# A change to a kernel

A Trainium2 kernel in raw Bass for eight cores. Each change is traced through the code before it is run; then its result is given, and at the end why.

## The inputs

From the reference program:

~~~python
D_MODEL = 2048
BATCH = 32
SEQ = 256
DEPTH = 1
DEC_BATCH = 8
DEC_SEQ = 1024
PAST_LEN = 256
GRID_W = 64
HEAD_DIM = 128
N_HEADS_TOTAL = D_MODEL // HEAD_DIM
N_HEADS_A = N_HEADS_TOTAL // 2
N_HEADS_B = N_HEADS_TOTAL - N_HEADS_A
N_KV_B = max(1, N_HEADS_B // 4)
MIX_WIDTH = N_HEADS_TOTAL * HEAD_DIM
WIN_H = 8
WIN_W = 16
D_FF = 5632
ROPE_THETA = 10000.0
EPS = 1e-6
Q_BLOCK = 128
NEG_INF = -1e30
A_WIDTH = N_HEADS_A * HEAD_DIM
B_Q_WIDTH = N_HEADS_B * HEAD_DIM
B_KV_WIDTH = N_KV_B * HEAD_DIM
IN_COLS = 3 * A_WIDTH + B_Q_WIDTH + 2 * B_KV_WIDTH
kernel_name = "hybrid_natten_gqa_dit_step"
def setup_inputs(seed: int = 0) -> dict:
    key = jax.random.key(seed)
    ks = jax.random.split(key, 24)
    f32 = jnp.float32
    nrm = lambda k, s, sc: jax.random.normal(k, s, f32) * sc
    return {
        "x_prompt": nrm(ks[0], (BATCH, SEQ, D_MODEL), 1.0),
        "x_sample": nrm(ks[1], (DEC_BATCH, DEC_SEQ, D_MODEL), 1.0),
        "c": nrm(ks[2], (DEC_BATCH, D_MODEL), 1.0),
        "cache_a_k": nrm(ks[3], (DEC_BATCH, DEPTH, N_HEADS_A, PAST_LEN, HEAD_DIM), 1.0),
        "cache_a_v": nrm(ks[4], (DEC_BATCH, DEPTH, N_HEADS_A, PAST_LEN, HEAD_DIM), 1.0),
        "cache_b_k": nrm(ks[5], (DEC_BATCH, DEPTH, N_KV_B, PAST_LEN, HEAD_DIM), 1.0),
        "cache_b_v": nrm(ks[6], (DEC_BATCH, DEPTH, N_KV_B, PAST_LEN, HEAD_DIM), 1.0),
        "c_ctx": nrm(ks[7], (D_MODEL,), 1.0),
        "w_mod": nrm(ks[8], (DEPTH, D_MODEL, 6 * D_MODEL), D_MODEL ** -0.5),
        "b_mod": nrm(ks[9], (DEPTH, 6 * D_MODEL), 0.01),
        "g_attn_pre": 1.0 + nrm(ks[10], (DEPTH, D_MODEL), 0.01),
        "g_attn_post": 1.0 + nrm(ks[11], (DEPTH, D_MODEL), 0.01),
        "g_ffn_pre": 1.0 + nrm(ks[12], (DEPTH, D_MODEL), 0.01),
        "g_ffn_post": 1.0 + nrm(ks[13], (DEPTH, D_MODEL), 0.01),
        "w_in": nrm(ks[14], (DEPTH, D_MODEL, IN_COLS), D_MODEL ** -0.5),
        "rpb": nrm(ks[15], (DEPTH, N_HEADS_A, 2 * WIN_H - 1, 2 * WIN_W - 1), 0.1),
        "g_qnorm": 1.0 + nrm(ks[16], (DEPTH, HEAD_DIM), 0.01),
        "g_knorm": 1.0 + nrm(ks[17], (DEPTH, HEAD_DIM), 0.01),
        "w_out": nrm(ks[18], (DEPTH, MIX_WIDTH, D_MODEL), MIX_WIDTH ** -0.5),
        "w_up": nrm(ks[19], (DEPTH, D_MODEL, 2 * D_FF), D_MODEL ** -0.5),
        "conv_w": nrm(ks[20], (DEPTH, 3, 2 * D_FF), 3 ** -0.5),
        "conv_b": nrm(ks[21], (DEPTH, 2 * D_FF), 0.01),
        "w_down": nrm(ks[22], (DEPTH, D_FF, D_MODEL), D_FF ** -0.5),
    }
~~~

## The kernel

This version passes the check below. Parts that the changes do not touch are left out, as marked.

~~~python
import numpy as np
from contextlib import ExitStack
import concourse.bass as bass
import concourse.mybir as mybir
from concourse.bass_utils import run_bass_kernel_spmd
F32 = mybir.dt.float32
BF16 = mybir.dt.bfloat16
AF = mybir.ActivationFunctionType
ALU = mybir.AluOpType
AX = mybir.AxisListType
D = 2048
T = 1024
# ... lines 13 to 22 left out
IN_COL = {"qA0": 0, "qA1": 512, "kA0": 1024, "kA1": 1536, "vA0": 2048, "vA1": 2560, "qB0": 3072, "qB1": 3584, "kvB": 4096}
ORDER_IN = ("qA0", "kA0", "vA0", "kvB", "qB0", "qB1", "kA1", "vA1", "qA1")
# ... lines 25 to 56 left out
    def wait_ge(self, sem, value):
        return self
# ... lines 59 to 66 left out
    def wait_ge(self, name, sem, value):
        if self.seen.get(name, 0) < value:
            self.e.wait_ge(sem, value)
            self.seen[name] = value
class Side:
    def __init__(self, gen, total):
# ... lines 73 to 75 left out
        self.live = True
    def step(self):
        try:
            self.t += next(self.gen)
        except StopIteration:
            self.live = False
        return self.live
    def finish(self):
        while self.step():
            pass
def corun(main, main_total, side, share=1.0):
    t = 0.0
    t0 = side.t
    want = (side.total - side.t) * share / main_total
    for c in main:
        t += c
        while side.live and side.t - t0 < t * want:
            if not side.step():
                break
# ... lines 95 to 104 left out
class Plan:
# ... lines 106 to 117 left out
    def add(self, *step):
        self.steps.append(step)
    def bank(self, banks, by):
        before = []
# ... lines 122 to 137 left out
    def later(self, delay, fn):
        while len(self.queue) < delay:
# ... lines 140 to 145 left out
    def flush(self, banks):
        n = 0
        while self.queue:
            n += 1
            self.tick(banks[n % len(banks)])
    def drain(self, side, banks):
        n = 0
        while side.live or self.queue:
            for _ in range(3):
                side.live and side.step()
# ... lines 156 to 160 left out
    def w_pump(self):
        while self.w_next < len(self.w):
# ... lines 163 to 178 left out
def slots():
    n = 0
    while True:
# ... lines 182 to 184 left out
MODS = {"qA0": (), "kA0": (), "vA0": (), "kvB": ((2, 0), (2, 1), (2, 2)), "qB0": ((2, 3), (3, 0)), "qB1": ((3, 1), (3, 2)),
        "kA1": ((3, 3), (4, 0)), "vA1": ((4, 1), (4, 2), (4, 3)), "qA1": ()}
B_STEPS = {0: [(h, s, 0) for h in range(8) for s in range(4)], 1: [(h, qb, c) for h in range(8) for qb in range(2) for c in range(10)]}
def plan_weights(p):
    s0, s1, s2 = W_AT
    first = [("c", 1, 0, s0), ("qA0", s1), ("c", 1, 1, s2), ("c", 1, 2, WX_AT), ("c", 1, 3, E_AT), ("kA0", s0), ("c", 0, 0, s2), ("c", 0, 1, WX_AT),
             ("c", 0, 2, E_AT), ("c", 0, 3, s2), ("vA0", WX_AT), ("kvB", s2), (2, 0), (2, 1), ("qB0", s0), (2, 2), ("qB1", s2), (2, 3),
             (3, 0), (3, 1), ("kA1", s0), (3, 2), (3, 3), ("vA1", s2), (4, 0), (4, 1), ("qA1", s0), (4, 2), (4, 3)]
    slot = slots()
    for g in GROUPS:
# ... lines 195 to 203 left out
        else:
            for nm in ORDER_IN:
                p.w_add("in%d%s" % (g, nm), "in", nm, 16, next(slot))
            homes = (next(slot), next(slot), next(slot), WX_AT)
        for j in (0, 1, 3, 2):
            p.w_add("out%d_%d" % (g, j), "out", j, 16, homes[j], ("X%d" % g,) if j == 3 else ())
        for qd in range(4):
            for c0, ncz in EG:
                head = qd == 0 and c0 == 0
                p.w_add("up%d_%d_%d" % (g, qd, c0), "up", (11 * qd + c0, ncz), 16, E_AT if head else next(slot), ("X%d" % g,) if head else ())
            for j in range(4):
                end = g == GROUPS[1] and qd == 3 and j == 3
                p.w_add("dn%d_%d_%d" % (g, qd, j), "dn", (qd, j), 11, H_AT if end else next(slot), ("HL",) if end else ())
                if g == GROUPS[0] and (qd, j) in M5:
                    e = (5, M5[qd, j])
                    p.w_add("m%d_%d" % e, "mod", e, 16, next(slot))
def plan_steps():
# ... lines 221 to 275 left out
    for k, nm in enumerate(("kA0", "qA0")):
# ... lines 277 to 285 left out
    for k, nm in enumerate(("kA0", "qA0")):
# ... lines 287 to 313 left out
    def dense_in(g, nm, dbanks, tbanks=None, mods=()):
        mods = list(mods)
        nmods = len(mods)
        turned = nm[:2] == "qA" or (nm[:2] == "kA" and g == 1)
        def nbank():
            dcnt[0] += 1
            return dbanks[dcnt[0] % len(dbanks)]
        for i in range(NT):
            b = nbank()
            key = (g, nm, i)
            if not turned:
                icnt[0] += 1
            ic = icnt[0]
            out = "q_out" if turned or (g, nm) == (1, "vA1") else "in_out"
            u = p.bank((b,), ((out, key),))
            for part in range(8):
                p.add("in_mm", key, b, part, turned, u)
                if part == 3:
                    p.tick(tbanks[ic % len(tbanks)] if tbanks is not None else dbanks[(dcnt[0] + 1) % len(dbanks)])
                if part < 7:
                    yield 0.4375
            if turned:
                p.add("turned_out", key, b)
            else:
                evict_tok(g, nm, i, b, ic)
            p.tick(None)
            yield 0.4375
            while mods and i + 1 >= 8 * (nmods - len(mods) + 1) // nmods:
                v, cq = mods.pop(0)
                mod_block(v, cq, nbank())
        p.w_done("in%d%s" % (g, nm), ("in_full", (g, nm, 7)))
        yield 0.1
# ... lines 346 to 355 left out
        before = p.turn(("stg", g), k3, key)
# ... lines 357 to 388 left out
                key = units[j]
                who = ("a_pt_a", "a_pt_d")[g and half and j % 2]
                p.add("a_t", key, j, who, p.bank((4,), ((who, key),)), units[j - 2] if j >= 2 else None)
                yield 0.45 if g else 0.25
            if i < n:
                key = units[i]
                assert ready(key[2])
                s0 = 2 * (i % 2)
                u = p.bank((s0, s0 + 1) if g else (s0,), (("a_e", key),))
                p.add("a_s", key, i, s0, u, p.newstat(6))
                yield 0.6 if g else 0.25
            if 0 <= i - 1 < n:
                p.add("a_p", units[i - 1], i - 1)
            if 0 <= i - 4:
                j = i - 4
                key = units[j]
                s = key[3]
                of = 4 if g else 2
                if s % of == 0:
                    o_use[0] = p.bank((5,), (("ot_A", key[:3] + (s // of,)),))
                p.add("a_o", key, j, ("a_pt_a", "a_pt_d")[g and half and j % 2], o_use[0], s % of == of - 1)
                yield 0.45 if g else 0.25
    def attn_B(g, sbanks, ozb):
        steps = B_STEPS[g]
        per = 10 if g else 1
        ns = len(steps)
        use = [()]
        lag = 3
        for i in range(ns + 2 + lag):
            if i < ns:
                h, s, c = steps[i]
                b = sbanks[i % len(sbanks)]
                p.add("b_s", g, i, h, s, c, b, p.bank((b,), (("b_e", (g, i)),)))
                yield 0.22
            if 0 <= i - 2 - lag and steps[i - 2 - lag][2] == per - 1:
                h, s, c = steps[i - 2 - lag]
                u = (i - 2 - lag) // per
                p.add("b_T", g, h, s, ozb[u % len(ozb)][0], u)
                yield 0.22
            if 0 <= i - 2 < ns:
                h, s, c = steps[i - 2]
                u = (i - 2) // per
                ob, zb = ozb[u % len(ozb)]
                if c == 0:
                    use[0] = p.bank((ob, zb) if g else (ob,), (("ot_B", (g, u)),))
                p.add("b_o", g, i - 2, h, s, c, ob, zb, use[0], u, p.newstat(4) if c == per - 1 else -1)
                yield 0.22
    def final(g):
        for t in (7, 4, 5, 6, 0, 1, 2, 3):
            p.add("fin_rs", g, t, p.newstat(3))
            yield 1.0
            p.add("fin", g, t, 1)
            yield 1.0
    for g in GROUPS:
        first = g == GROUPS[0]
        mods = MODS if first else {nm: () for nm in ORDER_IN}
        if first:
            p.add("mod_begin", 2, 140)
        else:
            sF = Side(final(GROUPS[0]), 10.0)
        for k, nm in enumerate(("qA0", "kA0", "vA0")):
            if first and k < 2:
                continue
            gen = dense_in(g, nm, (4, 5, 6, 7), (0, 1), mods[nm])
            if first:
                for _ in gen:
                    pass
                p.add("taps", p.bank((1,), (("taps", 0),)))
                for fn in go_on:
                    fn()
                p.add("bias_mask", 0)
            else:
                corun(gen, 28.5, sF, 1.0 / (3 - k))
        while not first and sF.t < 10.0:
            sF.step()
        p.flush((0, 1))
        if first:
            p.add("mod_begin", 3, OT_AT + 14)
        sA = Side(attn_A(g, 0, lambda h: True), 32 * 1.5 + 4 if g else 12.0)
        if not first:
# ... lines 469 to 474 stand in the diff
        if g:
            cgo = cache_A(g, 1, 194, 7)
            p.add("bias_load", 1)
            sB = Side(attn_B(g, (0, 1), ((2, 3), (4, 5))), 74.0)
# ... lines 479 to 485 stand in the diff
        sB.finish()
        p.flush((6, 7))
        p.also["out%d_3" % g] = (("b_pv", (g, len(B_STEPS[g]) - 1)),)
        p.also["up%d_0_0" % g] = p.also["out%d_3" % g] + ((("roped", (1, "qB1", 7)),) + tuple(("mr%d" % j, 2) for j in range(4)) if g else
                                                          tuple(("st%d" % k, p.ring[("stg", 0), k]) for k in range(3)))
        p.mark("X%d" % g)
        qdone = [0]
        sA = Side(attn_A(g, 1, lambda h, qdone=qdone: qdone[0] > h), 52.0 if g else 12.0)
        n = 0
        for c in dense_in(g, "qA1", (6, 7), None, mods["qA1"]):
            n += 1
            qdone[0] = n // 16
            lim = qdone[0] * (12.0 if g else 2.6) * 0.9
            k = 0
            while sA.live and sA.t < lim - (3.2 if g else 1.5) and k < 2:
                sA.step()
                k += 1
        qdone[0] = 99
        p.flush((6, 7))
        st0 = p.newstat(4)
        for j in range(2):
            p.add("o_begin", g, j, 6 + j, p.bank((6 + j,), (("o_g", (g, 0, j)),)))
        early = [(j, k) for ks in (range(0, 6), range(6, 8)) for j in range(2) for k in ks]
        n = 0
        while sA.live:
            sA.step()
            n += 1
            if n > 3 and n % 2 == 0 and early:
                p.add("o_part", g, 0, *early.pop(0))
        for jk in early:
            p.add("o_part", g, 0, *jk)
        p.add("gate_load", 0, g, 184)
        p.add("o_load", g, 0)
        p.add("o_load", g, 1)
        obn = 0
        for t in range(NT):
            st = p.newstat(4) if t else st0
            for j in range(4):
                if t or j > 1:
                    b = obn % 5
                    obn += 1
                    u = p.bank((b,), (("o_g", (g, t, j)),))
                    p.add("o_mm", g, t, j, b, u, st)
                else:
                    b = 6 + j
                if j == 2 and 0 < t < NT - 1:
                    p.add("o_load", g, t + 1)
                p.add("o_out", g, t, j, b, st)
                if t == NT - 1:
                    p.w_done("out%d_%d" % (g, j), ("o_full", (g, t, j)))
                if j == 2 and t > 1:
                    raw("o", g, t - 2, 6, 7)
            p.add("o_chain", g, t, st, p.newstat(6))
            if t == 5:
                modulate(g, 2, 0, 512)
        raw("o", g, 6, 6, 7)
        ecnt = 0
        side = None
        gates = {}
        for qd in range(4):
            for c0, ncz in EG:
                nm = "up%d_%d_%d" % (g, qd, c0)
                i0 = 11 * qd + c0
                if qd == 0 and c0 == 0:
                    use = {}
                    for ci in range(2):
                        for hf in (1, 0):
                            pb = 4 * ci + 2 * hf
                            use[ci, hf] = p.bank((pb,), (("conv", (g, i0 + ci, hf)),))
                            p.add("up_mm", g, i0 + ci, ci, hf, (0,), pb, use[ci, hf], nm)
                        if ci == 0:
                            modulate(g, 2, 512, 896)
                    p.add("put_mod", g, p.bank((5,), (("pm_a", g),)), p.bank((7,), (("pm_d", g),)))
                    for ci in range(2):
                        for hf in (1, 0):
                            pb = 4 * ci + 2 * hf
                            u = p.bank((pb + 1,), (("conv", (g, i0 + ci, hf)),))
                            p.add("up_mm", g, i0 + ci, ci, hf, (1,), pb, u, nm)
                            p.add("conv", g, i0 + ci, hf, pb, ci, None)
                        p.add("gate", g, i0 + ci, ci)
# ... lines 566 to 597 left out
            def down(t, j, b, u, k0, k1):
                p.add("dn_mm", g, qd, j, t, b, u, k0, k1)
# ... lines 600 to 612 left out
            for n, (j, t) in enumerate(seq):
# ... lines 614 to 620 left out
                if first or not last:
                    if side is not None and n % 3 == 1:
                        side.step()
# ... lines 624 to 641 left out
def build_program(stop_after=None):
# ... lines 643 to 679 left out
    with ExitStack() as es:
# ... lines 681 to 785 left out
        def to(name, key):
            sem = SHARED.get(name, name)
            return sem, sems.get(sem), at(sem, (name, key))
# ... lines 789 to 793 left out
        def tensor_engine(e):
# ... lines 795 to 936 left out
            def a_ready(key):
# ... lines 938 to 943 left out
                elif g == 1:
                    q.wait_ge(*to("q_out", (1, "qA1", 2 * h + s // 4)))
                    q.wait_ge(*to("q_out", (1, "kA1", 7)))
# ... lines 947 to 953 left out
            def a_s(key, i, s0, u, st):
# ... lines 955 to 959 left out
                if g == 0:
# ... lines 961 to 963 left out
                    m.then_inc(*by("a_full", key))
# ... lines 965 to 975 left out
                e.matmul(out=sc[:, nk:nk + 256], lhsT=lhs, rhs=kA[:, h, 0:256], start=True, stop=True).then_inc(*by("a_full", key))
# ... lines 977 to 1104 left out
            def dn_mm(g, qd, j, t, b, u, k0, k1):
# ... lines 1106 to 1111 left out
                q.wait_ge(*to("gate", (g, 11 * qd + k1 - 1)))
                for k in range(k0, k1):
                    m = e.matmul(out=bank(b), lhsT=gT[:, k, t * 128:(t + 1) * 128], rhs=W[:, k, :], start=k == 0, stop=k == 10)
                if k1 == 11:
# ... lines 1116 to 1123 left out
        def scalar_engine(e):
# ... lines 1125 to 1165 left out
            def fix(nm, tb, u, st):
# ... lines 1167 to 1169 left out
                for hh in range(4):
                    q.wait_ge(*to("kf_d", 2 * hh))
                    q.wait_ge(*to("kf_a", 2 * hh + 1))
                    if hh == 3:
                        q.wait_ge(*to("k_fix", 0))
                    e.activation(out=kA[:, hh, 256:1280], in_=kf[hh], func=AF.Identity, bias=stat(st + 4 + hh), scale=1.0).then_inc(*by("k_fix", hh))
# ... lines 1176 to 1326 left out
        def vector_engine(e):
# ... lines 1328 to 1391 left out
                q.wait_ge(*to("shT0", 0))
                e.tensor_copy(out=shT[:, :, 0:2].rearrange("p c r -> p r c"), in_=modcols[:, 1, :, :]).then_inc(*by("shT", 0))
            def modulate(g, vi, t0, t1, eng):
                if eng != "dve":
                    return
                of = "n1" if vi == 0 else "o"
                for t in range(t0 // 128, t1 // 128):
                    q.wait_ge(*to("hT_a", (of, g, t)))
                    q.wait_ge(*to("hT_d", (of, g, t)))
                q.wait_ge(*(to("modcols", (0, 3)) if vi == 0 else to("mb_cols", 3)))
                if vi:
                    q.wait_ge(*to("mb_cols", 4))
                for c in range(16):
                    i = e.tensor_scalar(out=hT[:, c, t0:t1], in0=hT[:, c, t0:t1], scalar1=modcols[:, vi, g, c:c + 1],
                                        scalar2=modcols[:, vi + 1, g, c:c + 1], op0=ALU.mult, op1=ALU.add)
                i.then_inc(*by("mod_d", (g, vi, t0)))
            def fix_part(nm, b):
                q.wait_ge(*to("fx_full", nm))
                e.tensor_copy(out=mf(FIX_AT[nm], 512), in_=bank(b)).then_inc(*by("fx_part", nm))
            def fix(nm, tb, u, st):
                g = GROUPS[0]
                sums = bank(tb).rearrange("p (k j r) -> p r k j", k=4, j=4)[:, 0:2, :, :]
                q.wait_ge(*to("fx_t", nm))
                e.tensor_reduce(out=stat(st, 8).rearrange("p (r h) -> p r h", r=2), in_=sums, axis=AX.X, op=ALU.add).then_inc(*by("fx_sum", nm))
                if nm == "kA0":
                    return
                q.wait_ge(*to("fx_sum", nm))
                q.wait_ge(*to("k_fix", 3))
                for hh in range(4):
                    q.wait_ge(*to("qf_d", 2 * hh))
                    q.wait_ge(*to("qf_a", 2 * hh + 1))
                    e.tensor_scalar(out=qA[:, hh, :].rearrange("p (r q) -> p r q", q=64), in0=qf[hh].rearrange("p (r q) -> p r q", q=64)[:, :, ::-1],
                                    scalar1=stat(st + 4 * g + hh), scalar2=SCALE, op0=ALU.add, op1=ALU.mult).then_inc(*by("q_fix", hh))
            def taps_T(u):
                q.wait_ge(*to("taps_t", 0))
                e.tensor_copy(out=taps[:, :, :], in_=PS[:, 512:512 + 352].rearrange("p (j c) -> p j c", j=4)).then_inc(*by("taps", 0))
            def cb(a, nat, b, u, kn, st):
                q.wait_ge(*to("cb_n", 0))
                e.tensor_reduce(out=stat(st), in_=stat(kn, 4), axis=AX.X, op=ALU.max).then_inc(*by("cb_mx", 0))
                q.wait_ge(*to("cb_mx", 0))
                e.tensor_copy(out=mf(nat + 1, 128), in_=stat(st).to_broadcast([128, 128])).then_inc(*by("cb_wide", 0))
                q.wait_ge(*to("cb_wt", 0))
                e.tensor_reduce(out=stat(st + 1), in_=bank(b)[:, 0:128], axis=AX.X, op=ALU.max).then_inc(*by("cb_max", 0))
                q.wait_ge(*to("cb_ex", 0))
                e.tensor_scalar(out=stat(st + 1), in0=stat(st + 1), scalar1=negB[:, 2:3], scalar2=-1.0, op0=ALU.mult, op1=ALU.mult).then_inc(*by("cb_nb", 0))
                q.wait_ge(*to("cb_nb", 0))
                q.wait_ge(*to("negB", 0))
                e.tensor_tensor(out=negB[:, 1:2], in0=stat(st + 1), in1=negB[:, 0:1], op=ALU.min).then_inc(*by("negB", 1))
            def bias_mask(half):
                q.wait_ge(*to("tb", half))
                q.wait_ge(*to("mask_in", 0))
                e.tensor_tensor(out=TB3, in0=TB3, in1=maskb[:, :].unsqueeze(1).to_broadcast([128, 64, 64]), op=ALU.add).then_inc(*by("bm_a", half))
                q.wait_ge(*to("bm_a", half))
                e.tensor_copy(out=TM[:, :, :, :], in_=TB[:, :, 3:13, :]).then_inc(*by("bm_b", half))
                q.wait_ge(*to("bm_b", half))
                e.memset(ap=TM[0:64, :, 8:10, :], constant=NEG)
                e.memset(ap=TM[64:128, :, 0:1, :], constant=NEG)
                e.memset(ap=TM[64:128, :, 9:10, :], constant=NEG).then_inc(*by("bmask", half))
            def mod_block(v, cq, b, u):
                mv, gg = mf(MOD_AT[v], 512), mf(MOD_AT[v] + 2, 512)
                q.wait_ge(*to("mb_full", (v, cq)))
                if cq == 0:
                    q.wait_ge(*to("bm", v))
                else:
                    q.wait_ge(*to("mb_sum", (v, cq - 1)))
                e.tensor_tensor(out=mv, in0=bank(b), in1=mv, op=ALU.add).then_inc(*by("mb_sum", (v, cq)))
                if cq == 3:
                    q.wait_ge(*to("mb_sum", (v, 3)))
                    if v in GSEL:
                        q.wait_ge(*to("gm", v))
                    if v == 4:
                        e.scalar_tensor_tensor(out=mv, in0=mv, scalar=1.0, in1=gg, op0=ALU.add, op1=ALU.mult).then_inc(*by("mb_fin", v))
                    elif v in (2, 5):
                        e.tensor_tensor(out=mv, in0=mv, in1=gg, op=ALU.mult).then_inc(*by("mb_fin", v))
            def mod_cols(v, tb, u):
                q.wait_ge(*to("mb_t", v))
                src = bank(tb).rearrange("p (k j r) -> p r j k", k=4, j=4)[:, 0:2, :, :]
                e.tensor_copy(out=modcols[:, MODCOL[v], :, :].rearrange("p g (j k) -> p g j k", j=4), in_=src).then_inc(*by("mb_cols", v))
            def turned_out(key, b):
                g, nm, i = key
# ... lines 1472 to 1477 stand in the diff
                                    in0=bank(b).rearrange("p (r q) -> p r q", q=64)[:, :, ::-1], scalar1=SCALE, scalar2=None,
                                    op0=ALU.mult).then_inc(*by("q_out", key))
                else:
                    e.tensor_scalar(out=qA[:, hh, tb * 512:(tb + 1) * 512], in0=bank(b), scalar1=SCALE, scalar2=None,
                                    op0=ALU.mult).then_inc(*by("q_out", key))
            def v_out(key, b):
                g, nm, t = key
                if nm == "vA1":
                    q.wait_ge(*to("in_full", key))
                    e.tensor_copy(out=vA[:, 2 + t, :, :], in_=bank(b).rearrange("p (h d) -> p h d", h=4)).then_inc(*by("q_out", key))
            def tok_out(key, b, stg, tmp, before, k3):
                g, nm, t = key
                q.wait_ge(*to("in_out", key))
                if tmp is None:
                    e.tensor_copy(out=vA[:, 2 + t, :, :], in_=mf(stg, 512).rearrange("p (h d) -> p h d", h=4)).then_inc(*by("tok_done", key))
                else:
                    if tmp[1] is not None:
                        q.wait_ge(*to("heads_t", tmp[1]))
                    e.tensor_copy(out=mb(tmp[0], 512), in_=mf(stg, 512)).then_inc(*by("tok_done", key))
            def norm_out(key, b, stg, sq, sq_before, before, k3, nh):
                if nh == 2:
                    if key[0] == 0:
                        q.wait_ge(*to("yo2", (1, 6, 0)))
                        q.wait_ge(*to("yo3", (1, 7, 0)))
                    q.wait_ge(*to("in_out", key))
                    if key[2] == 0:
                        e.memset(ap=vBs[:, :, :, 128:129], constant=1.0)
                    e.tensor_copy(out=vB(2 + key[2])[:, :, 0:128], in_=mf(stg, 512)[:, 256:512].rearrange("p (h d) -> p h d", h=2)).then_inc(*by("vB_out", key))
            def norm_sum(key, sq, st, nh):
                q.wait_ge(*to("tok_sq", key))
                e.tensor_reduce(out=stat(st, nh), in_=mf(sq, nh * 128).rearrange("p (h d) -> p h d", h=nh), axis=AX.X,
                                op=ALU.add).then_inc(*by("tok_sum", key))
            def norm_scale(key, stg, sq, tmp, st, nh, k3):
                g, nm, t = key
                direct = g == 0 and nh == 4
                out = mb(tmp[0], 512) if direct else mf(stg, 512)
                q.wait_ge(*to("tok_rs", key))
                if direct and tmp[1] is not None:
                    q.wait_ge(*to("heads_t", tmp[1]))
                for hh in range(nh):
                    hs = slice(hh * 128, (hh + 1) * 128)
                    i = e.scalar_tensor_tensor(out=out[:, hs], in0=mf(stg, 512)[:, hs], scalar=stat(st + 2 * nh + hh), in1=(gq_bc if nh == 4 else gk_bc)[:, :],
                                               op0=ALU.mult, op1=ALU.mult)
                if direct:
                    i.then_inc(*by("tok_done", key))
                    return
                i.then_inc(*by("tok_scaled", key))
                if g == 0:
                    if tmp[1] is not None:
                        q.wait_ge(*to("heads_t", tmp[1]))
                    q.wait_ge(*to("tok_scaled", key))
                    e.tensor_copy(out=mb(tmp[0], 256), in_=mf(stg, 256)).then_inc(*by("tok_done", key))
            def rope_sum(key, stg, sq, tmp, nh):
                s5, q5, o5 = halves(stg, sq, tmp[0], nh)
                q.wait_ge(*to("roped", key))
                if tmp[1] is not None:
                    q.wait_ge(*to("heads_t", tmp[1]))
                for bb in range(2):
                    i = e.tensor_tensor(out=o5[:, :, :, bb, :], in0=s5[:, :, :, bb, :], in1=q5[:, :, :, bb, :], op=ALU.subtract if bb == 0 else ALU.add)
                i.then_inc(*by("tok_done", key))
            def heads_T(key, who, tmp, nh, tb, u):
                if who != "T_d":
                    return
                q.wait_ge(*to("heads_t", key))
                for o in heads_room(key):
                    q.wait_ge(*to(*o))
                s3 = bankb(tb)[:, 0:nh * 128].rearrange("p (h t) -> p h t", h=nh)
                e.tensor_copy(out=heads_dst(key), in_=s3).then_inc(*by("T_d", key))
            def a_s(key, i, s0, u, st):
                g = key[0]
                q.wait_ge(*to("a_full", key))
                if g == 0:
                    e.tensor_reduce(out=stat(st, 2), in_=bank(s0).rearrange("p (a k) -> p a k", a=2), axis=AX.X, op=ALU.max,
                                    negate=True).then_inc(*by("a_mx", key))
                else:
                    nk = a_geom(key)[1] + 256
                    e.tensor_reduce(out=stat(st), in_=PS[:, s0 * 512:s0 * 512 + nk], axis=AX.X, op=ALU.max, negate=True).then_inc(*by("a_mx", key))
            def a_p(key, i):
                g = key[0]
                st = a_stat[key]
# ... lines 1558 to 1920 left out
~~~

## The check

Each version is built for the chip and then run in the instruction-level simulator with its race detector on. The run must end, and the outputs must be finite and agree with the reference within bounds. A version can fail by a data race, a semaphore race, a deadlock, NaN or inf, wrong values, a read of memory that it has not written, or a refusal by the build. The simulator fills memory that was never written with NaN and refuses most reads of bytes that still belong to an earlier tile.

## Change 1, to the kernel above

~~~diff
--- before.py
+++ after.py
@@ -469,6 +469,13 @@
             sA = Side(weave(sA.gen, sF.gen, 7), sA.total + 6.0)
         for k, nm in enumerate(("kvB", "qB0", "qB1")):
             corun(dense_in(g, nm, (6, 7), None, mods[nm]), 28.5, sA, (0.28, 0.38, 0.6)[k])
+        k1 = dense_in(g, "kA1", (6, 7), None, mods["kA1"])
+        n = 0
+        while g and sA.live and n < 20:
+            sA.step()
+            n += 1
+            if n > 2 and n % 2 == 0:
+                next(k1)
         p.drain(sA, (6, 7))
         if first:
             p.add("mod_begin", 4, 196)
@@ -479,7 +486,7 @@
         else:
             sB = Side(attn_B(g, (0, 1), ((4, -1), (5, -1), (2, -1), (3, -1))), 21.2)
         for k, nm in enumerate(("kA1", "vA1")):
-            corun(dense_in(g, nm, (6, 7), None, mods[nm]), 28.5, sB, 1.0 / (2 - k))
+            corun(dense_in(g, nm, (6, 7), None, mods[nm]) if k else k1, 28.5, sB, 1.0 / (2 - k))
             if k == 0 and g:
                 cgo()
                 p.add("bias_mask", 1)
@@ -1472,6 +1479,7 @@
                 hh, tb = i // 2, i % 2
                 q.wait_ge(*to("in_full", key))
                 if nm[0] == "k":
+                    q.wait_ge(*to("a_full", (1, 0, hh, 7)))
                     e.tensor_copy(out=kA[:, hh, 256 + tb * 512:256 + (tb + 1) * 512], in_=bank(b)).then_inc(*by("q_out", key))
                 elif g == 1:
                     e.tensor_scalar(out=qA[:, hh, tb * 512:(tb + 1) * 512].rearrange("p (r q) -> p r q", q=64),
~~~

### Trace

1. Hunks in order.
 - Plan, after the qB1 loop: builds `k1 = dense_in(g, "kA1", (6, 7), ...)` and, for g=1 only, steps sA up to 20 times. It advances k1 on each even n above 2, then calls `p.drain(sA, (6, 7))`. Touches banks 6 and 7, the delayed queue and the kA1 weights.
 - Plan, kA1/vA1 loop: `k1` replaces a fresh generator at k=0.
 - Vector engine, `turned_out`: adds a wait on `a_full (1, 0, hh, 7)` before the copy into `kA[:, hh, 256 + tb*512 : ...]`.

2. Does g=0 change? A generator body does not run when created, and `while g` is false at once. The drain meets no started k1, and corun consumes it as before. In g=0, `turned` is false for kA1, so the new wait is never reached there. Group 0 is unchanged.

3. Could kA0 reach the new wait? For the first group, `if first and k < 2: continue` skips qA0 and kA0. GROUPS is not printed, but `vB_out` for group 0 waits on `yo2 (1, 6, 0)`, so group 1 runs first. Only kA1 meets the wait.

4. Is the early write into kA safe? Half 0 of attention A reads `kA[:, h, ...]` on TensorE, and `a_full` sits on the unit's last score matmul, `rhs=kA[:, h, 0:256]`. The Trainium skill's TensorE page says MATMULs start and complete in program order, so earlier reads by that head are covered. The units list is left out, but a_o groups s by four with `s % of == of - 1` closing a group, consistent with s ascending to 7. The write/read race closes on the new wait.

5. Where does sA stand when k1 starts? Its yields sum to 32*(0.45+0.6+0.45) = 48, against a declared total of 52. Each dense_in yields 64*0.4375+0.1 = 28.1, against 28.5. Shares 0.28, 0.38 and 0.6 bring sA.t to about 14.4, 28.5 and then 42.6. About 5.4 of cost remains: roughly 10 to 13 yields, most of them `a_t` and `a_o`. Unit 7 was planned long before, so the wait for hh=0 has its producer earlier.

6. How far does k1 get? It advances at n=4, 6, 8 and so on. sA ends near n=12, making five or so advances. Each token needs eight: seven yields after parts 0 to 6, then part 7, `turned_out` and a yield. The first advance stops after part 0, the fourth after part 3 with its tick, and the fifth after part 4. Token 0 is thus left open in its bank, with parts 5 to 7 and `turned_out` not yet planned. Even all nine possible advances would leave token 1 open after part 0.

7. What does drain do with that open bank? k1 took it by `p.bank((b,), (("q_out", key),))`, so the next claimant is to wait for `q_out (1, "kA1", 0)`. dense_in's own tick avoids it by using `dbanks[(dcnt[0] + 1) % len(dbanks)]`. Drain is given both 6 and 7 and runs until the queue is empty; its tick lines are left out. The printed flush uses `banks[n % len(banks)]`, alternating without regard to k1.

8. Is anything left in the queue? qB1's tokens pass through norm, rope and transposed heads, with delayed work run by ticks. Only the tick at part 3 is gained inside k1, so a delay of two tokens leaves token 7's transposes for drain. The delays are not printed, so this is likely rather than shown.

9. Which bank is open? The starting dcnt is not printed. Counting from zero: vA0 8, kvB 8+3, qB0 8+2 and qB1 8+2 give 39, so k1's first bank is index 40 % 2 = 0, bank 6. If drain counts like flush, its first tick is bank 7 and its second is bank 6. A transpose claimed on bank 6 waits in TensorE's queue for `q_out (1, "kA1", 0)`. That needs kA1 parts 5 to 7, which come later in the same queue: a cycle.

10. Remaining places. Attention A uses banks 0 to 5, disjoint from k1. kA1's weight slot s0 last held qB0, finished earlier. k1's mods (3,3) and (4,0) come after token 3 and token 7, past `mod_begin` 4. The `cache_A` body is left out; `cgo()` still follows the whole kA1 loop.

11. Weighing: the kA overwrite is closed by the added wait. The open accumulation carried across a drain over its own bank is not closed by any printed line. Queue length and bank parity decide it, so the forecast is a deadlock on TensorE, with a pass if the leftover transposes miss the held bank.

Verdict before the run: it deadlocks (chance of passing: 42 in 100).

### Result

The version deadlocked.

~~~text
DeadlockException: Deadlock detected!
simulate(): machine quiescent with 5 timeline(s) still parked — deadlock:
  Core 0: DVE waits for PE, PE waits for DVE.
  Core 0: DVE is stuck at I-21124 (EventSemaphore, just before kernel.py:1483): in_full (Sem105) is 32 and must be >= 33. PE I-2204 (Matmult, kernel.py:930) would add 1, but comes 41 instructions after I-2163, where PE is stuck; 95 more instructions would add to it.
  Core 0: PE is stuck at I-2163 (EventSemaphore, just before kernel.py:942): q_out (Sem145) is 0 and must be >= 1. DVE I-21125 (TensorCopy, kernel.py:1483) would add 1, but comes 1 instruction after I-21124, where DVE is stuck; 39 more instructions would add to it.
  Core 0: SP is stuck at I-24982 (EventSemaphore, just before kernel.py:1789): a_o (Sem109) is 32 and must be >= 64. PE I-3702 (Matmult, kernel.py:1019) would add 1, but comes 1539 instructions after I-2163, where PE is stuck; 63 more instructions would add to it.
  Core 0: ACT is stuck at I-17694 (EventSemaphore, just before kernel.py:1236): heads_t (Sem110) is 21 and must be >= 22. PE I-2168 (Matmult, kernel.py:942) would add 1, but comes 5 instructions after I-2163, where PE is stuck; 42 more instructions would add to it.
  Core 0: PL is stuck at I-24643 (EventSemaphore, just before kernel.py:1696): mb_full (Sem108) is 7 and must be >= 8. PE I-2472 (Matmult, kernel.py:910) would add 1, but comes 309 instructions after I-2163, where PE is stuck; 8 more instructions would add to it.
~~~

## Trying a fix

Steps 6, 7 and 9 found this cycle. PE at I-2163 needs `q_out` 1, DVE's I-21125; DVE at I-21124 needs `in_full` 33, PE's I-2204, 41 instructions later. The fix is to finish k1's open token before `p.drain`.

~~~diff
--- before.py
+++ after.py
@@ -477,4 +477,6 @@
             if n > 2 and n % 2 == 0:
                 next(k1)
+        for _ in range((1 - n // 2) % 8 if n > 3 else 0):
+            next(k1)
         p.drain(sA, (6, 7))
         if first:
~~~

The advances so far number n // 2 - 1, and a token takes eight yields. The added loop completes that multiple, so part 7 and `turned_out` precede every drain claim; five advances gain three, nine gain seven. Group 0 has n = 0 and gains none. The copy's `a_full` producer for head 0 is already planned. The remaining risk is a later fault that the deadlock hid, such as an unordered access to `kA`, or left-out tick behaviour; a pass is more likely. Chance of passing: 80 in 100.

The patched version passed the check.

The run confirms that closing the open token ends the deadlock; the patched version was not run on a chip. This cures the fault and keeps the change; up to seven more `k1` parts are now planned before the drain instead of after it.

## Why change 1 failed

The matmuls that an open bank's release depends on must be planned before any TensorE work that claims that bank and so waits for the release. The rule follows from the code and the message: an engine's in-order queue cannot wait for its own later work. Before the change no `kA1` generator had started when the drain ran, so no token of it held a bank.

A chip would hang too, since PE's wait precedes the matmul that DVE needs.

The trace in hindsight. Steps 6, 7 and 9 decided it, and they hold on the open token, the drain over its bank and the cycle.

Step 8 is false in its count: "leaves token 7's transposes for drain". `kvB`, `qB0` and `qB1` give 24 `heads_t` counts in this group and 21 had been reached, so three tokens' transposes, likely those of `qB1` tokens 5 to 7, were unfinished.

Left-out lines or guesses carried step 8's delay, step 9's starting `dcnt` and drain's bank order, and step 6's stopping point, an estimate. The result settles that a transpose remained and met the held bank; whether that was bank 6 or 7, it does not say. Step 4's added wait also stands in the patched version, where no race was reported.

To carry over. When a plan generator is advanced part-way ahead of a drain or flush, count its yields per claimed bank and check that the claim is closed before the drain can claim that bank, since one in-order queue cannot wait for its own later work.
